# A change to a kernel

A Trainium2 kernel in raw Bass. Each change is traced through the code before it is run; then its result is given, and at the end why.

## The inputs

From the reference program:

~~~python
D_MODEL = 1024
BATCH = 1
SEQ = 256
DEPTH = 1
CHUNK = 64
RNN_WIDTH = 1024
RNN_BLOCKS = 16
RNN_BLOCK_DIM = RNN_WIDTH // RNN_BLOCKS
CONV_WIDTH = 4
LRU_C = 8.0
FOX_HEADS = 16
FOX_HEAD_DIM = 64
FOX_WIDTH = FOX_HEADS * FOX_HEAD_DIM
QUERY_BLOCK = 128
N_BRANCHES = 2
IN_COLS = 2 * RNN_WIDTH + 3 * FOX_WIDTH + FOX_HEADS + N_BRANCHES * D_MODEL
N_EXPERTS = 32
TOP_K = 4
D_FF = 1024
SWIGLU_LIMIT = 7.0
SWIGLU_ALPHA = 1.702
RMS_EPS = 1e-6
kernel_name = "hybrid_rglru_fox_moe_block"
_drawn_inputs = setup_inputs
def setup_inputs(seed: int = 0) -> dict:
    key = jax.random.key(seed)
    ks = jax.random.split(key, 24)
    f32 = jnp.float32
    nrm = lambda k, shape, scale: jax.random.normal(k, shape, f32) * scale
    u = jax.random.uniform(ks[9], (RNN_WIDTH,), f32, 0.9, 0.999)
    sig_l = u ** (1.0 / LRU_C)
    lru_lambda = jnp.log(sig_l) - jnp.log1p(-sig_l)
    return {
        "x": nrm(ks[0], (BATCH, SEQ, D_MODEL), 1.0),
        "g_mix": 1.0 + nrm(ks[1], (D_MODEL,), 0.02),
        "w_in": nrm(ks[2], (D_MODEL, IN_COLS), D_MODEL ** -0.5),
        "conv_w": nrm(ks[3], (CONV_WIDTH, RNN_WIDTH), CONV_WIDTH ** -0.5),
        "conv_b": nrm(ks[4], (RNN_WIDTH,), 0.01),
        "w_rg": nrm(ks[5], (RNN_BLOCKS, RNN_BLOCK_DIM, RNN_BLOCK_DIM), RNN_BLOCK_DIM ** -0.5),
        "b_rg": nrm(ks[6], (RNN_WIDTH,), 0.01),
        "w_ig": nrm(ks[7], (RNN_BLOCKS, RNN_BLOCK_DIM, RNN_BLOCK_DIM), RNN_BLOCK_DIM ** -0.5),
        "b_ig": nrm(ks[8], (RNN_WIDTH,), 0.01),
        "lru_lambda": lru_lambda,
        "b_f": 2.0 + nrm(ks[10], (FOX_HEADS,), 0.1),
        "w_lru_out": nrm(ks[11], (RNN_WIDTH, D_MODEL), RNN_WIDTH ** -0.5),
        "w_fox_out": nrm(ks[12], (FOX_WIDTH, D_MODEL), FOX_WIDTH ** -0.5),
        "w_o": nrm(ks[13], (D_MODEL, D_MODEL), D_MODEL ** -0.5),
        "g_ffn": 1.0 + nrm(ks[14], (D_MODEL,), 0.02),
        "w_router": nrm(ks[15], (D_MODEL, N_EXPERTS), D_MODEL ** -0.5),
        "b_router": nrm(ks[16], (N_EXPERTS,), 0.01),
        "w_gate_up": nrm(ks[17], (N_EXPERTS, D_MODEL, 2 * D_FF), D_MODEL ** -0.5),
        "b_gate_up": nrm(ks[18], (N_EXPERTS, 2 * D_FF), 0.01),
        "w_down": nrm(ks[19], (N_EXPERTS, D_FF, D_MODEL), D_FF ** -0.5),
        "b_down": nrm(ks[20], (N_EXPERTS, D_MODEL), 0.01),
        "g_final": 1.0 + nrm(ks[21], (D_MODEL,), 0.02),
    }
def setup_inputs(seed=0):
    import zlib
    import numpy as np
    out = dict(_drawn_inputs(seed))
    spreads = {}
    factors = {'b_rg': 26.616, 'b_ig': 25.74, 'b_gate_up': 8.0, 'b_down': 8.0, 'g_final': 20.972}
    for name, (base, spread) in spreads.items():
        noise = np.random.default_rng([zlib.crc32(name.encode()), seed]).standard_normal(out[name].shape)
        drawn = base * np.exp(spread * noise) if base else spread * noise
        out[name] = __import__('jax').numpy.asarray(drawn.astype(out[name].dtype))
    for name, factor in factors.items():
        out[name] = (out[name] * factor).astype(out[name].dtype)
    return out
~~~

## The kernel

This version passes the check below. Parts that the changes do not touch are left out, as marked.

~~~python
import math
from contextlib import ExitStack
import numpy as np
import concourse.bass as bass
from concourse import mybir
F32 = mybir.dt.float32
F32R = mybir.dt.float32r
I32 = mybir.dt.int32
ALU = mybir.AluOpType
ACT = mybir.ActivationFunctionType
AX = mybir.AxisListType
P = 128
S, D = 256, 1024
TT = S // P
KT = D // P
HEADS, HD = 16, 64
N_EXP, TOP_K, FF = 32, 4, 1024
CONV = 4
RMS_EPS = 1e-6
LRU_C = 8.0
LIMIT, ALPHA = 7.0, 1.702
MASKED = -1e30
BIG = 3.0e38
CC = 256
CHUNK = 2048
MIX_RING = 5
SLOTS = 64
ROUNDS = S // SLOTS
PAIRS = N_EXP // 2
GU_CHUNKS, DN_CHUNKS = KT, KT // 2
EXP_CHUNKS = GU_CHUNKS + DN_CHUNKS
ALL_CHUNKS = N_EXP * EXP_CHUNKS
C_LRU, C_K, C_Q, C_V, C_LG, C_GL, C_GF, C_WL, C_WF, C_WO = (4 * i for i in range(10))
MIX_CHUNKS = 40
W_IN_COL = {C_LRU: 0, C_K: 3072, C_Q: 2048, C_V: 4096, C_LG: 1024, C_GL: 5136, C_GF: 6160}
F_COL = 5120
assert MIX_CHUNKS % MIX_RING == 0
def together(e0):
    return [(e, c) for lo, hi in ((0, GU_CHUNKS), (GU_CHUNKS, EXP_CHUNKS)) for e in (e0, e0 + 1) for c in range(lo, hi)]
ORDER = together(0) + [(e, c) for e in range(2, N_EXP - 2) for c in range(EXP_CHUNKS)] + together(N_EXP - 2)
PLACE = {ec: q for q, ec in enumerate(ORDER)}
SCRATCH = 1024
N_PLACES = 24
PAIR_AT = [0, 2, 4, 6, 8, 10, 20, 22, 12, 14, 16, 18]
SINGLES = 12
QUAD_AT = [0, 4, 8, 20, 12, 16]
FIRST = [p + i for p in PAIR_AT for i in range(2)]
COMB_AT = 16
QUAD_FROM, QUAD_TO = EXP_CHUNKS * 8, EXP_CHUNKS * (N_EXP - 4)
def plan():
    loads = [(h, 1, FIRST[h % N_PLACES]) for h in range(N_PLACES + SINGLES)]
    for turn, h in enumerate(range(N_PLACES + SINGLES, QUAD_FROM, 2)):
        loads.append((h, 2, PAIR_AT[(turn + SINGLES // 2) % len(PAIR_AT)]))
    for turn, h in enumerate(range(QUAD_FROM, ALL_CHUNKS, 4)):
        p = QUAD_AT[turn % len(QUAD_AT)]
        if h < QUAD_TO:
            loads.append((h, 4, p))
        elif h < ALL_CHUNKS - 2 * DN_CHUNKS:
            loads += [(h, 2, p), (h + 2, 2, p + 2)]
        else:
            loads += [(h + m, 1, p + m) for m in range(4)]
    return loads
LOADS = plan()
BY_HALVES = range(N_PLACES - 4, N_PLACES)
AFTER, COUNT, LOAD_OF, PLACE_OF, TOTAL = [], [], {}, {}, [0] * N_PLACES
_last = {}
for _i, (_h, _n, _p) in enumerate(LOADS):
    AFTER.append(max((_last.get(_p + _m, -1) for _m in range(_n))))
    TOTAL[_p] += 2 if _i in BY_HALVES else 1
    COUNT.append(TOTAL[_p])
    for _m in range(_n):
        _last[_p + _m] = _h + _m
        LOAD_OF[_h + _m], PLACE_OF[_h + _m] = _i, _p + _m
EARLY = {12: 0, 14: 1, 16: 2, 18: 3, 20: 4, 22: 5, 24: 6, 29: 7, 33: 8, 36: 9, 37: 10, 38: 11}
GFIN_PLACE, YO_PLACE = 0, 4
BDN_LOAD = next(i for i, (h, _, _) in enumerate(LOADS) if h >= 12 * EXP_CHUNKS)
NVEC = 72
V_GMIX, V_CONVW, V_CONVB, V_BRG, V_BIG, V_LAM, V_GFFN = 0, 8, 40, 48, 56, 64, 72
def hybrid_block(nc, x, g_mix, w_in, conv_w, conv_b, w_rg, b_rg, w_ig, b_ig, lru_lambda, b_f,
                 w_lru_out, w_fox_out, w_o, g_ffn, w_router, b_router, w_gate_up, b_gate_up,
                 w_down, b_down, g_final, out):
    ctx = ExitStack()
    with ctx:
        def sb(name, shape, dt=F32):
            return ctx.enter_context(nc.sbuf_tensor(name, shape, dt))
        def bank(name):
            return ctx.enter_context(nc.psum_tensor(name, [P, 512], F32))
        def sem(name):
            return ctx.enter_context(nc.semaphore(name))
        def alias(name, shape, dt, at):
            return nc.alloc_sbuf_tensor_at(name, shape, dt, offset=at)
        BUF = 4 * CHUNK
        PADDED = 4 * KT * (S + CONV - 1)
        slab_bytes = 26 * BUF + PADDED
        sb("slab", [P, slab_bytes // 4])
        where = [nc.sbuf_base - slab_bytes]
        def take(n=BUF):
            at = where[0]
            where[0] += n
            return at
        def room(name, n):
            sb(name, [P, n // 4])
            return nc.sbuf_base - n
        in_order = ["spare", "spare2", "spare3", "spare4", "spare5", "spare6", "spare7", "lg", "k", "v", "q", "att", "xc", "mix2",
                    "mix3", "whi0", "r", "i", "whi1", "mix4", "mix0", "hl", "mix1", "lp"]
        place_at = [take(PADDED if n == "lp" else BUF) for n in in_order]
        at = dict(zip(in_order, place_at))
        mix_at = [at[f"mix{i}"] for i in range(MIX_RING)]
        mix = [alias(f"mix{i}", [P, CHUNK], F32, at) for i, at in enumerate(mix_at)]
        whi_at = [at[f"whi{i}"] for i in range(2)]
        w_hi = [alias(f"w_hi{i}", [P, KT, CC], F32R, at) for i, at in enumerate(whi_at)]
# ... lines 112 to 118 left out
        XC = alias("XC", [P, KT, S], F32, xc_at)
        r_at, i_at = at["r"], at["i"]
        R = alias("R", [P, KT, S], F32, r_at)
        I = alias("I", [P, KT, S], F32, i_at)
        y_hi = alias("y_hi", [P, KT, S], F32R, r_at)
        y_lo = alias("y_lo", [P, KT, S], F32R, i_at)
        LG = alias("LG", [P, KT, S], F32, lg_at)
        Q = alias("Q", [P, KT, S], F32, q_at)
        K = alias("K", [P, KT, S], F32, k_at)
        V = alias("V", [P, TT, D], F32, v_at)
        gl_at = take()
        GL = alias("GL", [P, KT, S], F32, gl_at)
        GF = alias("GF", [P, KT, S], F32, lp_at)
        probs_at = at["att"]
        L = alias("L", [P, 2, 3 * P], F32, probs_at)
        PT = alias("PT", [P, 2, 3 * P], F32, probs_at + 4 * 2 * 3 * P)
        bias_at = room("bias", 4 * 512)
        bias = [alias(f"bias{i}", [P, 3 * P], F32, b) for i, b in enumerate((bias_at, probs_at + 2 * 4 * 2 * 3 * P))]
        decay_rows = nc.dram_tensor("decay_rows", [HEADS, 3 * P], F32, kind="Internal").ap()
# ... lines 138 to 152 left out
        def flat(t):
            return t[:, :, :].rearrange("p a b -> p (a b)")
        gate_w = flat(GL)[:, 0:1024].rearrange("p (j o) -> p j o", j=KT)
        wf = flat(V)[:, 0:KT * 2 * HEADS].rearrange("p (k n) -> p k n", k=KT)
# ... lines 157 to 166 left out
        def as_read(t):
            return t.rearrange("q t (m i n) -> q t m i n", m=2, i=4)
        assert [place_at[p] for p in FIRST] == [at[n] for n in (
            "spare", "spare2", "spare3", "spare4", "spare5", "spare6", "spare7", "lg", "k", "v", "q", "att",
            "mix0", "hl", "mix1", "lp",
            "xc", "mix2", "mix3", "whi0", "r", "i", "whi1", "mix4")]
        slot = [alias(f"slot{i}", [P, CHUNK], F32, p) for i, p in enumerate(place_at)]
        pairs = {i: alias(f"pair{i}", [P, 2 * CHUNK], F32, place_at[i]) for i in sorted({p for _, n, p in LOADS if n == 2})}
        quads = {i: alias(f"quad{i}", [P, 4 * CHUNK], F32, place_at[i]) for i in QUAD_AT}
        spill = 8
        yo = slot[YO_PLACE].rearrange("p (t d) -> p t d", t=TT)
        h2T_tail = alias("h2T_tail", [P, 2, S], F32, gl_at + 4 * 512)
        def strips(c):
            return as_read(x2)[:, :, c // 2, :, c % 2 * 64:c % 2 * 64 + 64]
        def h2T_at(k):
            return x_sb[:, k % 2, k // 2 * S:(k // 2 + 1) * S] if k < KT - 2 else h2T_tail[:, k % 2, :]
        bgu = alias("bgu", [P, 512], F32, bias_at)
        combT = flat(x_sb)[:, 512:512 + S]
        gfin_b = slot[GFIN_PLACE][:, 0:D]
        junk = [slot[GFIN_PLACE][:, D:2 * D], yo[:, 1, :]]
        gate = flat(x_sb)[:, 0:512]
        selW = flat(x_sb)[:, 512:1024].rearrange("p (t i n) -> p t i n", t=TT, i=2)
# ... lines 189 to 191 left out
        Y = flat(x_sb)[:, 1536:2048]
# ... lines 193 to 198 left out
        EW = N_EXP + TOP_K
# ... lines 200 to 212 left out
        acc_pair = [ctx.enter_context(nc.psum_tensor(n, [P, 1024], F32)) for n in ("s", "pt")]
# ... lines 214 to 223 left out
        mix_loaded = [sem(f"mix{i}_loaded") for i in range(MIX_RING)]
        loaded = [sem(f"slot{i}_loaded") for i in range(N_PLACES)]
        x_loaded = [sem(f"x{t}_loaded") for t in range(TT)]
        rows_loaded, gatew_loaded, small_loaded, late_loaded = (
# ... lines 228 to 273 left out
        def mixer_chunk_src(c):
            g = c // 4 * 4
            if g == C_V:
                pair, half = divmod(c - g, 2)
                col = W_IN_COL[g] + pair * 2 * CC
                return w_in[half * D // 2:(half + 1) * D // 2, col:col + 2 * CC].rearrange("(k p) n -> p k n", p=P)
            if g in W_IN_COL:
                w, col = w_in, W_IN_COL[g] + (c - g) * CC
            else:
                w, col = {C_WL: w_lru_out, C_WF: w_fox_out, C_WO: w_o}[g], (c - g) * CC
            return w[:, col:col + CC].rearrange("(k p) n -> p k n", p=P)
        @block.sync
        def _(sp):
            for t in range(TT):
                sp.dma_start(x_sb[:, t, :], x[0, t * P:(t + 1) * P, :]).then_inc(x_loaded[t], 16)
            def load_src(e, c, n):
                if c < GU_CHUNKS:
                    rows, i0 = w_gate_up[bass.ds(e, 1), c // 4 * 4 * P:(c // 4 + 1) * 4 * P, :], c % 4
                else:
                    j, i0 = divmod(c - GU_CHUNKS, 2)
                    rows = w_down[bass.ds(e, 1), 4 * j * P:4 * (j + 1) * P, :]
                return rows.rearrange("e (p i) n -> p (e i n)", i=4)[:, i0 * CHUNK:(i0 + n) * CHUNK]
            free_after = {mix_at[i]: (lambda c=MIX_CHUNKS - MIX_RING + i: sp.wait_ge(chunk_done, c + 1)) for i in range(MIX_RING)}
            for name in ("spare", "spare2", "spare3", "spare4", "spare5", "spare6", "spare7"):
# ... lines 298 to 306 left out
            free_after[whi_at[0]] = lambda: sp.wait_ge(chunk_done, MIX_CHUNKS - 1)
            def load_expert(load):
                h, n, p = LOADS[load]
                e, c = ORDER[h]
                if AFTER[load] < 0:
                    free_after[place_at[p]]()
                else:
                    sp.wait_ge(chunk_done, MIX_CHUNKS + AFTER[load] + 1)
                to = {1: slot, 2: pairs, 4: quads}[n][p]
                if n < 4 or c < GU_CHUNKS:
                    sp.dma_start(to[:, :], load_src(e, c, n)).then_inc(loaded[p], 16)
                else:
                    sp.dma_start(to[:, :].rearrange("p (m x) -> p m x", m=2),
                                 w_down[bass.ds(e, 1), :, :].rearrange("e (m p i) n -> p (e m) (i n)", m=2, p=P)).then_inc(loaded[p], 16)
            def load_bias(head):
                if head >= 2:
                    sp.wait_ge(logits_ready, head - 1)
                sp.dma_start(bias[head % 2][:, :], decay_rows[head:head + 1, :].broadcast_to([P, 3 * P])).then_inc(bias_loaded[head % 2], 16)
# ... lines 325 to 330 left out
                                 w_router.rearrange("(m p i) n -> p m (i n)", p=P, i=4)).then_inc(small_loaded, 16)
                    sp.dma_start(brt[:, :], b_router.rearrange("(a n) -> a n", a=1).broadcast_to([P, N_EXP])).then_inc(small_loaded, 16)
                if c in EARLY:
                    load_expert(EARLY[c])
                if c >= MIX_RING:
                    sp.wait_ge(chunk_done, c - MIX_RING + 1)
                if c == 0:
                    for part, landed in enumerate((first_front, mix_loaded[0])):
                        ks = slice(part * KT // 2, (part + 1) * KT // 2)
                        sp.dma_start(mix[0].rearrange("p (k n) -> p k n", k=KT)[:, ks, :], mixer_chunk_src(0)[:, ks, :]).then_inc(landed, 16)
                    continue
                sp.dma_start(mix[c % MIX_RING].rearrange("p (k n) -> p k n", k=KT // 2 if c // 4 * 4 == C_V else KT),
                             mixer_chunk_src(c)).then_inc(mix_loaded[c % MIX_RING], 16)
                if c == C_V + 3:
                    sp.wait_ge(cum_ready, 1)
                    sp.dma_start(decay_rows[:, 0:P], fz[:, 3, 0:P]).then_inc(decay_stored, 16)
                    sp.dma_start(decay_rows[:, P:], fz[:, 3, :]).then_inc(decay_stored, 16)
                    sp.wait_ge(decay_stored, 32)
                    load_bias(0)
                    load_bias(1)
                elif C_V + 5 <= c < C_V + 3 + HEADS:
                    load_bias(c - (C_V + 3))
                if c == 7:
                    for w, first in ((w_rg, 0), (w_ig, 1)):
                        heads = w.rearrange("(j two) i o -> two i j o", two=2)
                        for h in range(2):
                            o0 = HD * ((first + h) % 2)
                            sp.dma_start(gate_w[HD * h:HD * h + HD, :, o0:o0 + HD], heads[h]).then_inc(gatew_loaded, 16)
            load_expert(len(EARLY))
            sp.wait_ge(logits_ready, HEADS)
            for q in range(4):
                sp.dma_start(bgu[q * N_EXP:(q + 1) * N_EXP, :], b_gate_up[:, q * 512:(q + 1) * 512]).then_inc(late_loaded, 16)
            for load in range(len(EARLY) + 1, BY_HALVES[0]):
                load_expert(load)
            for part in range(2):
                if part == 0:
                    sp.wait_ge(half_chunk, 3)
                else:
                    sp.wait_ge(chunk_done, MIX_CHUNKS)
                for load in BY_HALVES:
                    h, _, p = LOADS[load]
                    cols = slice(part * CHUNK // 2, (part + 1) * CHUNK // 2)
                    sp.dma_start(slot[p][:, cols], load_src(*ORDER[h], 1)[:, cols]).then_inc(loaded[p], 16)
            for load in range(BY_HALVES[-1] + 1, len(LOADS) - 1):
                if load == BDN_LOAD:
                    sp.wait_ge(selw_ready, 1)
                    for g in range(4):
                        sp.dma_start(bdn[g * N_EXP:(g + 1) * N_EXP, :], b_down[:, g * CC:(g + 1) * CC]).then_inc(late_loaded, 16)
                load_expert(load)
            h, _, p = LOADS[-1]
            sp.wait_ge(chunk_done, MIX_CHUNKS + AFTER[-1] + 1)
            for part, landed in enumerate((loaded[p], end_loaded)):
                cols = slice(part * CHUNK // 2, (part + 1) * CHUNK // 2)
                sp.dma_start(slot[p][:, cols], load_src(*ORDER[h], 1)[:, cols]).then_inc(landed, 16)
            sp.wait_ge(chunk_done, MIX_CHUNKS + max(_last[GFIN_PLACE], _last[GFIN_PLACE + 3]) + 1)
            sp.dma_start(gfin_b, g_final.rearrange("(a n) -> a n", a=1).broadcast_to([P, D])).then_inc(norm_loaded, 16)
            sp.wait_ge(flag_ready, 1)
            over = sp.value_load(flag_i[0:1, 0:1], min_val=0, max_val=1)
            with sp.If(over > 0):
                sp.wait_ge(chunk_done, MIX_CHUNKS + ALL_CHUNKS)
                with sp.Fori(1, ROUNDS) as r:
                    with sp.Fori(0, N_EXP) as e:
                        for c in range(EXP_CHUNKS):
                            sp.wait_ge(chunk_done, r * ALL_CHUNKS + e * EXP_CHUNKS + (MIX_CHUNKS + c - EXP_CHUNKS + 1))
                            sp.dma_start(slot[spill + c][:, :], load_src(e, c, 1)).then_inc(loaded[spill + c], 16)
            sp.end_ifs()
            for n, (t, h) in enumerate(((0, 0), (0, 1), (1, 0))):
                sp.wait_ge(final_ready, n + 1)
                sp.dma_start(out[0, t * P:(t + 1) * P, h * 512:(h + 1) * 512],
                             yo[:, t, h * 512:(h + 1) * 512]).then_inc(out_stored, 16)
            sp.wait_ge(out_stored, 16 * TT * 2)
        @block.gpsimd
        def _(g):
            steps = [0]
            def link(ins):
                steps[0] += 1
                ins.then_inc(gp_step, 1)
                g.wait_ge(gp_step, steps[0])
            link(g.memset(ident[:, :], 0.0))
            g.affine_select(out=ident[:, :], in_=ident[:, :], compare_op=ALU.not_equal, fill=1.0, base=0,
                            pattern=[[-1, P]], channel_multiplier=1).then_inc(ident_ready, 1)
            link(g.memset(pick[:, :], 0.0))
# ... lines 413 to 431 left out
            g.wait_ge(first_hi_rear, 1)
            g.tensor_tensor(w_lo[0][:, KT // 2:, :], mix[0][:, CHUNK // 2:].rearrange("p (k n) -> p k n", k=KT // 2),
                            w_hi[0][:, KT // 2:, :].bitcast(F32), ALU.subtract).then_inc(first_lo_back, 1)
            for head in range(HEADS):
# ... lines 436 to 447 left out
        def _(act):
            steps = [0]
            def link(ins):
                steps[0] += 1
                ins.then_inc(act_step, 1)
                act.wait_ge(act_step, steps[0])
# ... lines 454 to 471 left out
            def evac(c):
# ... lines 473 to 475 left out
                if g == C_V:
                    if j % 2:
                        for t in range(TT):
                            act.activation(V[:, t, (j - 1) * CC:(j + 1) * CC], v_banks[j // 2][t][:, :], ACT.Identity).then_inc(act_evac, 1)
                    return
                elif g == C_LRU:
                    dst = lru_pad[:, 2 * j:2 * j + 2, CONV - 1:]
# ... lines 483 to 485 left out
            def split(c):
                act.wait_ge(mix_loaded[c % MIX_RING], 16 * (c // MIX_RING + 1))
                if c >= 2:
                    act.wait_ge(chunk_done, c - 1)
                act.activation(w_hi[c % 2][:, :, :], mix[c % MIX_RING].rearrange("p (k n) -> p k n", k=KT),
                               ACT.Identity).then_inc(hi_ready, 1)
            def after_chunk(c):
                if c + 2 < MIX_CHUNKS:
                    split(c + 2)
                if c < C_WL:
                    evac(c)
            def first_tap(c):
                act.wait_ge(preset, 3)
                act.wait_ge(act_evac, c + 1)
                for j in (2 * c, 2 * c + 1):
                    act.activation(XC[:, j, :], lru_pad[:, j, 0:S], ACT.Identity, scale=vec[:, V_CONVW + j:V_CONVW + j + 1],
                                   bias=vec[:, V_CONVB + j:V_CONVB + j + 1]).then_inc(tap_ready, 1)
# ... lines 503 to 554 left out
            for s in range(HEADS + 2):
# ... lines 556 to 564 left out
                if s < HEADS:
                    act.wait_ge(logits_ready, s + 1)
                    for q, (lo, hi) in enumerate(((0, P), (P, 3 * P))):
                        n = 2 * (s % 2) + q
                        act.activation(L[:, s % 2, lo:hi], L[:, s % 2, lo:hi], ACT.Exp, scale=1 / math.sqrt(HD),
                                       bias=stat[:, 8 + n:9 + n], accum_out=stat[:, 12 + n:13 + n]).then_inc(exp_ready, 1)
                if s % 2 == 0 and s >= 4:
                    j = s // 2 - 2
                    act.wait_ge(o_psum, 2 * j + 2)
# ... lines 574 to 644 left out
            def hg_copy(p):
                act.wait_ge(gathered, p * 2 + 1)
                for k in range(KT // 2):
                    ins = act.activation(hg[:, k, :, :], ga[:, k * P:(k + 1) * P].rearrange("p (i s) -> p i s", i=2), ACT.Identity,
                                         scale=gain[:, k // 4, k % 4:k % 4 + 1])
                ins.then_inc(hga_ready, 1)
            def sigmoid_of(n, to=sig):
                act.wait_ge(gate_ready, n + 1)
                act.activation(to[:, :], gate, ACT.Sigmoid, scale=ALPHA).then_inc(sig_ready, 1)
            def actT_copy(n, to=actT, src=pj[0]):
                act.wait_ge(act_transposed, n + 1)
                act.activation(to, src[:, :].rearrange("p (j h s) -> p j h s", h=2, s=SLOTS), ACT.Identity).then_inc(actT_ready, 1)
            def selWT_copy(p, src=pj[1]):
                act.wait_ge(selw_transposed, p + 1)
                act.activation(selWT, src[:, :].rearrange("p (i n) -> p i n", i=2), ACT.Identity).then_inc(selwt_ready, 1)
            def Y_copy(n, chunks=None):
                act.wait_ge(chunk_done, n * EXP_CHUNKS + (MIX_CHUNKS + EXP_CHUNKS) if chunks is None else chunks)
                act.activation(Y, gb[:, :], ACT.Identity).then_inc(y_ready, 1)
            def first_copy(j, ready):
                for k in (2 * j, 2 * j + 1):
                    ins = act.activation(hg[:, k, :, :], quarter_bank[j][:, k % 2 * P:(k % 2 + 1) * P].rearrange("p (i s) -> p i s", i=2),
                                         ACT.Identity, scale=gain[:, k // 4, k % 4:k % 4 + 1])
                    ins.then_inc(ready, 1)
# ... lines 668 to 738 left out
        def _(dve):
            v = nc.vector
            steps = [0]
            def link(ins):
                steps[0] += 1
                ins.then_inc(dve_step, 1)
                dve.wait_ge(dve_step, steps[0])
# ... lines 746 to 755 left out
            for half in range(2):
                cols = slice(half * 512, (half + 1) * 512)
                v.tensor_scalar(xs[:, 0, cols], x_sb[:, 0, cols], stat[:, 4:5], None, ALU.mult).then_inc(xs_ready, 1)
            dve.wait_ge(rms_ready, 2)
            v.reciprocal(stat[:, 5:6], stat[:, 3:4]).then_inc(tile1_scale, 1)
# ... lines 761 to 808 left out
            def half_log1p_start(e, y, w, q):
                link(v.tensor_scalar(w, e, 2.0, None, ALU.add))
                link(v.reciprocal(w, w))
                link(v.tensor_tensor(y, e, w, ALU.mult))
                link(v.tensor_tensor(w, y, y, ALU.mult))
                link(v.tensor_scalar(q, w, 1.0 / 15.0, None, ALU.mult))
            def half_log1p_end(y, w, q):
                for k in (13, 11, 9, 7, 5, 3):
                    link(v.scalar_tensor_tensor(q, q, 1.0 / k, w, ALU.add, ALU.mult))
                link(v.scalar_tensor_tensor(q, q, 1.0, y, ALU.add, ALU.mult))
            def decay(j):
                dve.wait_ge(ri_ready, 4 * j + 2)
                v.tensor_scalar(R[:, j, :], R[:, j, :], lam[:, 0, j:j + 1], None, ALU.mult).then_inc(loga_ready, 1)
# ... lines 822 to 861 left out
            def merge_lru(c):
                dve.wait_ge(branch_gates, 2)
                dve.wait_ge(chunk_done, C_WL + c + 1)
                v.tensor_tensor(mg[:, 2 * c:2 * c + 2, :], pj[c % 2][:, :].rearrange("p (a s) -> p a s", a=2),
                                GL[:, 2 * c:2 * c + 2, :], ALU.mult).then_inc(dve_evac, 1)
# ... lines 867 to 951 left out
            def build_onehot(p):
                v.tensor_copy(onehot[:, :, :].rearrange("p (i h) s -> p i h s", i=2),
                              half_pick[:, bass.ds(p * 2, 2), :].unsqueeze(3).broadcast_to([P, 2, 2, SLOTS])).then_inc(onehot_ready, 1)
            split_lower(C_WO + 1)
            link(v.memset(lg[:, :, 0:TOP_K], BIG))
# ... lines 957 to 963 left out
            def add_last(t):
                v.tensor_tensor(strips(3)[:, t, :, :].rearrange("q i n -> q n i"),
                                x_sb[:, t, 3 * CC:].rearrange("q (n i) -> q n i", i=4),
                                pj[1 - t][:, t * CC:(t + 1) * CC].rearrange("q (n i) -> q n i", i=4), ALU.add).then_inc(x2_last, 1)
            def copy_h2T(t):
                dve.wait_ge(h2T_psum, 4 + 2 * t)
                cols = slice(t * P, (t + 1) * P)
                v.tensor_copy(h2T_tail[:, :, cols], acc[1][1][:, :].rearrange("p (a b) -> p a b", a=2)[:, :, cols]).then_inc(h2T_last, 1)
            def sum_squares(t):
                dve.wait_ge(sumsq2, TT * 3 + t + 1)
                v.tensor_reduce(stat[:, 20 + t:21 + t], stat[:, 48 + 4 * t:52 + 4 * t], AX.X, ALU.add).then_inc(sumsq2_ready, 1)
            def rms_inverse(t):
                dve.wait_ge(rms2, t + 1)
                link(v.reciprocal(stat[:, 26 + t:27 + t], stat[:, 22 + t:23 + t]))
            def logits(t):
                dve.wait_ge(router_psum, t + 1)
                link(v.scalar_tensor_tensor(lg[:, t, TOP_K:], (ga, gb)[t][:, 0:N_EXP], stat[:, 26 + t:27 + t],
                                            brt[:, :], ALU.mult, ALU.add))
                link(v.max(top8[:, t, :], lg[:, t, :]))
            def mask(t):
                link(v.match_replace(rep[:, t, :], top8[:, t, :], lg[:, t, :], -BIG))
                v.tensor_tensor(msk[:, t, :], rep[:, t, TOP_K:], lg[:, t, TOP_K:], ALU.not_equal).then_inc(mask_ready, 1)
            def negate_top(t):
                v.tensor_scalar(stat[:, 30 + t:31 + t], top8[:, t, TOP_K:TOP_K + 1], -1.0, None, ALU.mult).then_inc(neg_top, 1)
            def positions(t):
                dve.wait_ge(mask_ready, t + 1)
                dve.wait_ge(pos_psum, t + 1)
                link(v.scalar_tensor_tensor(pos[:, t, :], pos_at[t], 1.0, msk[:, t, :], ALU.add, ALU.mult))
# ... lines 992 to 1002 left out
            def combine_weights():
                dve.wait_ge(exp_top, TT)
                link(v.tensor_tensor(expw[:, :, :], expw[:, :, :], msk[:, :, :], ALU.mult))
                link(v.reduce_sum(stat[:, 32:34], expw[:, :, :], AX.X))
                link(v.reciprocal(stat[:, 34:36], stat[:, 32:34]))
                v.tensor_tensor(comb, expw[:, :, :], stat[:, 34:36].unsqueeze(2).broadcast_to([P, TT, N_EXP]), ALU.mult).then_inc(comb_ready, 1)
                dve.wait_ge(comb_ready, 1)
            def find_overflow():
                dve.wait_ge(maxT_psum, 1)
                link(v.reduce_max(flag[0:1, 0:1], po[0:1, 0:P], AX.X))
                link(v.tensor_scalar(flag[0:1, 1:2], flag[0:1, 0:1], float(SLOTS) + 0.5, None, ALU.is_gt))
                v.tensor_copy(flag_i[0:1, 0:1], flag[0:1, 1:2]).then_inc(flag_ready, 1)
            def select(p, t):
                for i in range(2):
                    e = 2 * p + i
                    ins = v.tensor_scalar(sel[:, t, i, :], iota[:, 0, :], pos[:, t, e:e + 1], stat[:, 26 + t:27 + t], ALU.is_equal,
                                          ALU.mult)
                return ins
            def build_sel(p):
                select(p, 0)
                select(p, 1).then_inc(sel_ready, 1)
            def weigh_sel(p):
                for t in range(TT):
                    for i in range(2):
                        e = 2 * p + i
                        ins = v.tensor_scalar(selW[:, t, i, :].rearrange("p (u s) -> p u s", u=2), iota[:, :, :], pos[:, t, e:e + 1],
                                              comb[:, t, e:e + 1], ALU.is_equal, ALU.mult)
                ins.then_inc(selw_ready, 1)
            def build_sel_at(p, marks):
                v.tensor_tensor(sel, iota[:, :, :].unsqueeze(1).broadcast_to([P, TT, 2, SLOTS]),
                                pos[:, :, bass.ds(p * 2, 2)].unsqueeze(3).broadcast_to([P, TT, 2, SLOTS]),
                                ALU.is_equal).then_inc(marked, 1)
                dve.wait_ge(marked, marks + 1)
                v.tensor_tensor(sel.rearrange("p t i s -> p t (i s)"), sel.rearrange("p t i s -> p t (i s)"),
                                stat[:, 26:28].unsqueeze(2).broadcast_to([P, TT, P]), ALU.mult).then_inc(sel_ready, 1)
            def weigh_sel_at(p, marks):
                wide = [P, 2, 2, SLOTS]
                halves = [selW[:, t, :, :].rearrange("p i (u s) -> p i u s", u=2) for t in range(TT)]
                for t in range(TT):
                    v.tensor_tensor(halves[t], iota[:, :, :].unsqueeze(1).broadcast_to(wide),
                                    pos[:, t, bass.ds(p * 2, 2)].unsqueeze(2).unsqueeze(3).broadcast_to(wide),
                                    ALU.is_equal).then_inc(marked, 1)
                dve.wait_ge(marked, marks + 3)
                for t in range(TT):
                    ins = v.tensor_tensor(halves[t], halves[t],
                                          comb[:, t, bass.ds(p * 2, 2)].unsqueeze(2).unsqueeze(3).broadcast_to(wide), ALU.mult)
                ins.then_inc(selw_ready, 1)
            def hg_copy(p):
                dve.wait_ge(gathered, p * 2 + 2)
                v.tensor_tensor(hg[:, KT // 2:, :, :].rearrange("p i e s -> p i (e s)"),
                                gb[:, :].rearrange("p (i n) -> p i n", i=4),
                                gain[:, 1, :].unsqueeze(2).broadcast_to([P, KT // 2, P]), ALU.mult).then_inc(hgb_ready, 1)
            def glu_of(n, chunks=None, sig=sig):
                dve.wait_ge(chunk_done, n * EXP_CHUNKS + (MIX_CHUNKS + GU_CHUNKS) if chunks is None else chunks)
                v.tensor_scalar(gate, pj[0][:, :], LIMIT, None, ALU.min).then_inc(gate_ready, 1)
                v.tensor_scalar(up, pj[1][:, :], LIMIT, -LIMIT, ALU.min, ALU.max).then_inc(up_ready, 1)
                dve.wait_ge(gate_ready, n + 1)
                dve.wait_ge(sig_ready, n + 1)
                v.tensor_tensor(gate, gate, sig[:, :], ALU.mult).then_inc(glu_ready, 1)
                dve.wait_ge(up_ready, n + 1)
                dve.wait_ge(glu_ready, n + 1)
                v.scalar_tensor_tensor(up, up, 1.0, gate, ALU.add, ALU.mult).then_inc(act_ready, 1)
# ... lines 1065 to 1076 left out
            def first_copy(j, ready):
                v.tensor_tensor(hg[:, 2 * j:2 * j + 2, :, :].rearrange("p k i s -> p k (i s)"),
                                quarter_bank[j][:, 0:2 * P].rearrange("p (k n) -> p k n", k=2),
                                gain[:, j // 2, j % 2 * 2:j % 2 * 2 + 2].unsqueeze(2).broadcast_to([P, 2, P]), ALU.mult).then_inc(ready, 1)
# ... lines 1081 to 1123 left out
            def inverse(t):
                return v.reciprocal(stat[:, 44 + t:45 + t], stat[:, 64 + t:65 + t])
            def final(t, h):
                cols = slice(h * 512, (h + 1) * 512)
                v.scalar_tensor_tensor(yo[:, t, cols], acc[t][h][:, :], stat[:, 44 + t:45 + t], gfin_b[:, cols],
                                       ALU.mult, ALU.mult).then_inc(final_ready, 1)
            def mean_of_half(t, half):
                return v.tensor_scalar(stat[:, 72 + t:73 + t], half, 1.0 / D, RMS_EPS, ALU.mult, ALU.add)
# ... lines 1132 to 1147 left out
        def _(pe):
            mm = nc.tensor.matmul
            pe.wait_ge(ident_ready, 1)
            def stay_awake(count, to=pj[1]):
                for _ in range(count):
                    mm(to[:, 0:P], ident[:, :], ident[:, :], start=True, stop=True)
# ... lines 1154 to 1167 left out
            def transpose_vectors():
                pe.wait_ge(rows_loaded, 96)
                for i in range(4):
                    nc.tensor.transpose(ga[:, NVEC + 2 * i:NVEC + 2 * i + 2], g2[:, :].rearrange("m (n i) -> m i n", i=4)[:, i, :], ident[0:2, 0:2])
                nc.tensor.transpose(ga[:, 0:NVEC], rows[0:NVEC, :], ident[0:NVEC, 0:NVEC]).then_inc(vec_psum, 1)
            def free_pj(c):
                if c - 2 >= C_WL:
                    pe.wait_ge(dve_evac, c - 1 - C_WL)
                elif c >= 2:
                    pe.wait_ge(act_evac, {C_V + 1: C_V, C_V + 2: C_V, C_V + 3: C_V, C_V + 4: C_V + 2}.get(c, c - 1))
# ... lines 1178 to 1197 left out
            def chunk(c):
# ... lines 1199 to 1207 left out
                for a, k in order:
                    if a == 0 and k == KT // 2:
                        pe.wait_ge(lo_back_ready, c)
                    if c == C_WO and a == 0 and (k % 2 == 0 or k == KT - 1):
                        pe.wait_ge(m_hi_ready, k // 2 + 1 + k // (KT - 1))
                        pe.wait_ge(m_lo_ready, k // 2 + 1 + k // (KT - 1))
                    for n, (w, x_) in enumerate(((w_hi[b], a_hi), (w_hi[b], a_lo), (w_lo[r], a_hi))):
                        if g == C_WO:
                            lhs, rhs = x_[:, k, a * P:(a + 1) * P], w[:, k, :]
                        else:
                            lhs, rhs = w[:, k, a * P:(a + 1) * P], x_[:, k, :]
                        to = gb[:, 0:S] if c == C_WF + 3 and a else pj[b][:, a * S:(a + 1) * S]
                        last = mm(to, lhs, rhs, start=(k == 0 and n == 0 and (a == 0 or c != C_WO)), stop=(k == KT - 1 and n == 2),
                                  skip_group_check=(c == C_WO))
                    if c == C_WF + 3 and (a, k) == (0, KT - 1):
                        last.then_inc(half_chunk, 1)
                last.then_inc(chunk_done, 1)
            def first_chunk():
                front, rear = range(0, KT // 2), range(KT // 2, KT)
                def product(w, x_, k, first=False, end=False):
                    for a in range(2):
                        last = mm((pj[0], gb)[a][:, 0:S], w[0][:, k, a * P:(a + 1) * P], x_[:, k, :], start=first, stop=end)
                    return last
                transpose_vectors()
                pe.wait_ge(vec_ready, 1)
# ... lines 1233 to 1262 left out
            def forget_product():
                pe.wait_ge(hT32_ready, KT)
                pe.wait_ge(vec_ready, 2)
                pe.wait_ge(small_loaded, 64)
                for k in range(KT):
                    r0 = k % 4 * 2 * HEADS
                    last = mm(pt[r0:r0 + 2 * HEADS, 0:S], wf[:, k, :], hT32[:, k, :], start=(k < 4), stop=(k >= 4))
                last.then_inc(f_psum, 1)
            def sum_f_parts():
                pe.wait_ge(f_parts_ready, 1)
                pe.wait_ge(pick_ready, 1)
                mm(po[0:2 * HEADS, 0:S], pick[:, 0:2 * HEADS], f_parts, start=True, stop=True).then_inc(f_psum, 1)
# ... lines 1275 to 1291 left out
            for s in range(HEADS + 2):
                if s < HEADS and s % 2 == 0:
                    if s % 4 == 0:
                        pe.wait_ge(act_evac, C_Q + s // 4 + 1)
# ... lines 1296 to 1311 left out
                if 1 <= s <= HEADS:
# ... lines 1313 to 1317 left out
                    last.then_inc(pt_psum, 1)
                if s >= 3 and s % 2:
                    j = (s - 3) // 2
                    pe.wait_ge(pt_ready, 2 * j + 2)
# ... lines 1322 to 1340 left out
            def x2_transpose(c, tiles=range(TT)):
                pe.wait_ge(dve_evac, C_WO - C_WL + c // 2 + 2)
                if c >= 2:
                    pe.wait_ge(x2_last, tiles[0] + 1)
                for j in range(2):
                    for t in tiles:
                        last = nc.tensor.transpose(acc[c // 2][c % 2][:, j * S + t * P:j * S + (t + 1) * P],
                                                   x2[:, t, (2 * c + j) * P:(2 * c + j + 1) * P], ident[:, :])
                last.then_inc(h2T_psum, 1)
            def route(c, t):
                for k in (2 * c, 2 * c + 1):
                    last = mm((ga, gb)[t][:, 0:N_EXP], h2T_at(k)[:, t * P:(t + 1) * P], wr[:, k, :], start=(k == 0),
                              stop=(k == KT - 1))
                return last
            def last_chunk():
                b, r = (MIX_CHUNKS - 1) % 2, (MIX_CHUNKS - 1) % MIX_RING
                pe.wait_ge(lo_front_ready, MIX_CHUNKS)
                free_pj(MIX_CHUNKS - 1)
                for t in range(TT):
                    for k in range(KT):
                        if t == 0 and k == KT // 2:
                            pe.wait_ge(lo_back_ready, MIX_CHUNKS - 1)
                        if t == 0 and k == KT - 2:
                            pe.wait_ge(h2T_ready, 2)
                            route(0, 0)
                            route(1, 0)
                        if t == 1 and k == 3:
                            x2_transpose(2, (0,))
                            x2_transpose(3, (0,))
                        if t == 1 and k == KT - 1:
                            pe.wait_ge(h2T_ready, 3)
                            route(2, 0)
                            pe.wait_ge(h2T_last, 1)
                            route(3, 0).then_inc(router_psum, 1)
                        for n, (w, x_) in enumerate(((w_hi[b], y_hi), (w_hi[b], y_lo), (w_lo[r], y_hi))):
                            last = mm(pj[b - t][:, t * CC:(t + 1) * CC], x_[:, k, t * P:(t + 1) * P], w[:, k, :],
                                      start=(k == 0 and n == 0), stop=(k == KT - 1 and n == 2))
                        if k == (KT - 1, KT // 2 - 1)[t]:
                            last.then_inc(half_chunk, 1)
# ... lines 1380 to 1402 left out
            def transpose_max():
                pe.wait_ge(maxp_ready, 1)
                nc.tensor.transpose(po[0:1, 0:P], stat[:, 36:37], ident[:, :]).then_inc(maxT_psum, 1)
            def add_residual(t, h):
                mm(acc[t][h][:, :], ident[:, :], as_read(x2)[:, t, h, :, :].rearrange("q i n -> q n i"), start=False, stop=True,
                   skip_group_check=True)
            def gather_half(b):
                for k in range(b * KT // 2, (b + 1) * KT // 2):
                    for t in range(TT):
                        last = mm((ga, gb)[b][:, k % 4 * P:(k % 4 + 1) * P], x2[:, t, k * P:(k + 1) * P], sel[:, t, :, :],
                                  start=(t == 0), stop=(t == TT - 1))
                last.then_inc(gathered, 1)
            def gate_up_bias(i, start=True):
                for b in range(2):
                    half = slice(b * 2 * N_EXP, (b + 1) * 2 * N_EXP)
                    mm(pj[b][:, :], onehot[half, 2 * i:2 * i + 2, :].rearrange("p h s -> p (h s)"), bgu[half, :], start=start,
                       stop=False, skip_group_check=not start)
            def gate_up(i, chunk_at, pair=None, between=None):
                if pair != 0:
                    gate_up_bias(i)
                for c in range(GU_CHUNKS):
                    w = chunk_at(c)
                    if between:
                        between(c)
                    if pair == 0 and c == 3:
                        gather_tile(2, 1)
                        gather_tile(3, 1)
                    if pair == 0 and c % 4 < 2:
                        pe.wait_ge(first_by_act, c // 2 + c % 2 + 1)
                    elif pair == 0 and c % 2 == 0:
                        pe.wait_ge(first_by_dve, c // 4 + 1)
                    if pair == 0 and c == 2:
                        pe.wait_ge(late_loaded, 64)
                        pe.wait_ge(onehot_ready, 1)
                        gate_up_bias(0, start=False)
                    if c == KT // 2 and pair:
                        pe.wait_ge(hgb_ready, pair)
                    for q in range(4):
                        h = SLOTS * (q % 2)
                        last = mm(pj[q // 2][h:h + SLOTS, :], hg[:, c, i, :], w[:, q * 512:(q + 1) * 512],
                                  start=(pair == 0 and c == 0), stop=(c == GU_CHUNKS - 1), skip_group_check=(pair == 0))
                    last.then_inc(chunk_done, 1)
            def transpose_selW(to=pj[1]):
                for i in range(2):
                    for t in range(TT):
                        last = nc.tensor.transpose(to[:, (i * TT + t) * P:(i * TT + t + 1) * P], selW[:, t, i, :], ident[:, :])
                last.then_inc(selw_transposed, 1)
            def transpose_act(to=pj[0]):
                for j in range(4):
                    last = nc.tensor.transpose(to[:, j * P:(j + 1) * P],
                                               up.rearrange("p (r i) -> p i r", i=4)[:, j, :], ident[:, :])
                last.then_inc(act_transposed, 1)
            def transpose_comb():
                for t in range(TT):
                    for g in range(4):
                        last = mm(pj[1][g * N_EXP:(g + 1) * N_EXP, t * P:(t + 1) * P], comb[:, t, :], ident[:, :], start=True, stop=True)
                last.then_inc(combT_psum, 1)
            def add_down_bias():
                for step in range(2):
                    for t, g in ((0, step), (0, step + 2), (1, 1 - step), (1, 3 - step)):
                        rows_g = slice(g * N_EXP, (g + 1) * N_EXP)
                        mm(acc[t][g // 2][:, g % 2 * CC:(g % 2 + 1) * CC], combT[rows_g, t * P:(t + 1) * P], bdn[rows_g, :],
                           start=False, stop=True, skip_group_check=True).then_inc(combT_psum, 1)
                    pe.wait_ge(combT_psum, 5 + 4 * step)
            def down(i, chunk_at, actT=actT, to=gb, which=range(DN_CHUNKS), second_half=None):
                for c in which:
                    w = chunk_at(GU_CHUNKS + c)
                    for a in range(2):
                        f = 2 * c + a
                        if second_half and f == KT - 1:
                            second_half()
                        for q in range(2):
                            h = SLOTS * q
                            last = mm(to[h:h + SLOTS, :], actT[:, f % 4, f // 4, :],
                                      w[:, a * D + q * 512:a * D + (q + 1) * 512], start=(f == 0), stop=(f == KT - 1))
                    last.then_inc(chunk_done, 1)
            def scatter(i, t, first=False, Y=Y, signal=None):
                for q in range(2):
                    h = SLOTS * q
                    last = mm(acc[t][q][:, :], selWT[h:h + SLOTS, i, t * P:(t + 1) * P], Y[h:h + SLOTS, :],
                              start=first, stop=True, skip_group_check=True)
                    if signal and q == 0:
                        last.then_inc(signal, 1)
                last.then_inc(scattered, 1)
            def gather_tile(j, t):
                for k in (2 * j, 2 * j + 1):
                    last = mm(quarter_bank[j][:, k % 2 * P:(k % 2 + 1) * P], x2[:, t, k * P:(k + 1) * P], sel[:, t, :, :],
                              start=(t == 0 and k % 2 == 0), stop=(t == TT - 1), skip_group_check=True)
                if t == TT - 1:
                    last.then_inc(gathered_early if j < 2 else gathered, 1)
            pe.wait_ge(sel_first, 1)
            gather_tile(0, 0)
            gather_tile(2, 0)
            pe.wait_ge(mask_ready, 2)
            mm(pos_at[1], tri, msk[:, 1, :], start=False, stop=True).then_inc(pos_psum, 1)
            gather_tile(1, 0)
            gather_tile(3, 0)
            pe.wait_ge(sel_ready, 1)
            gather_tile(0, 1)
            gather_tile(1, 1)
            def chunk_of(n, c):
                h = PLACE[n, c]
                load = LOAD_OF[h]
                if h == LOADS[load][0]:
                    pe.wait_ge(loaded[PLACE_OF[h]], 16 * COUNT[load])
                first, n_halves, p = LOADS[load]
                return {1: slot, 2: pairs, 4: quads}[n_halves][p][:, bass.ts(h - first, CHUNK)]
            def early_transposes(c):
                if c == 2:
                    pe.wait_ge(act_ready, 1)
                    transpose_act(pt)
                if c == 4:
                    pe.wait_ge(flag_ready, 1)
                    pe.wait_ge(selw_ready, 1)
                    transpose_selW(po)
            gate_up(0, lambda c: chunk_of(0, c), 0)
            pe.wait_ge(sel_ready, 2)
            gather_half(0)
            transpose_max()
            pe.wait_ge(gate_ready, 1)
            pe.wait_ge(up_ready, 1)
            gate_up(1, lambda c: chunk_of(1, c), between=early_transposes)
            pe.wait_ge(actT_ready, 1)
            down(0, lambda c: chunk_of(0, c), actT_first)
            pe.wait_ge(act_ready, 2)
            transpose_act()
            pe.wait_ge(y_ready, 1)
            gather_half(1)
            pe.wait_ge(selwt_ready, 1)
            for t in range(TT):
                scatter(0, t, True)
            pe.wait_ge(actT_ready, 2)
            pe.wait_ge(hgb_ready, 1)
            down(1, lambda c: chunk_of(1, c))
            for n in range(2, N_EXP - 1):
                p, i = divmod(n, 2)
                def chunk_at(c):
                    return chunk_of(n, c)
                if i == 0:
                    pe.wait_ge(hga_ready, p)
                    pe.wait_ge(onehot_ready, p + 1)
                else:
                    pe.wait_ge(selwt_ready, p + 1)
                gate_up(i, chunk_at, p if i == 0 else None)
                if p + 1 < PAIRS:
                    if i == 0:
# ... lines 1549 to 1563 left out
                pe.wait_ge(actT_ready, n + 1)
                if i == 1 and p + 1 < PAIRS:
                    pe.wait_ge(hgb_ready, p + 1)
                if n == COMB_AT:
# ... lines 1568 to 1593 left out
            with pe.If(over > 0):
                with pe.Fori(1, ROUNDS) as r:
                    with pe.Fori(0, PAIRS) as p:
# ... lines 1597 to 1603 left out
                        for i in range(2):
                            n = r * N_EXP + p * 2 + i
                            def chunk_at(c):
                                pe.wait_ge(loaded[spill + c], n * 16 + 16 * (TOTAL[spill + c] - N_EXP + 1))
                                return slot[spill + c][:, :]
                            gate_up(i, chunk_at)
                            pe.wait_ge(act_ready, n + 1)
# ... lines 1611 to 1621 left out
_INS = ["x", "g_mix", "w_in", "conv_w", "conv_b", "w_rg", "b_rg", "w_ig", "b_ig", "lru_lambda", "b_f", "w_lru_out",
        "w_fox_out", "w_o", "g_ffn", "w_router", "b_router", "w_gate_up", "b_gate_up", "w_down", "b_down", "g_final"]
def kernel(**inputs):
# ... lines 1625 to 1628 left out
    for name in _INS:
        a = np.ascontiguousarray(inputs[name])
        arrays[f"in_{name}"] = a
        args.append(nc.dram_tensor(f"in_{name}", a.shape, mybir.dt.from_np(a.dtype), kind="ExternalInput").ap())
    out = nc.dram_tensor("out_0", inputs["x"].shape, F32, kind="ExternalOutput").ap()
    hybrid_block(nc, *args, out)
    r = run_bass_kernel_spmd(nc, [arrays], core_ids=[0])
    return r.results[0]["out_0"]
~~~

## The check

Each version is built for the chip and then run in the instruction-level simulator with its race detector on. The run must end, and the outputs must be finite and agree with the reference within bounds. A version can fail by a data race, a semaphore race, a deadlock, NaN or inf, wrong values, a read of memory that it has not written, or a refusal by the build. The simulator fills memory that was never written with NaN and refuses most reads of bytes that still belong to an earlier tile.

## Change 1, to the kernel above

~~~diff
--- before.py
+++ after.py
@@ -66,7 +66,7 @@
 _last = {}
 for _i, (_h, _n, _p) in enumerate(LOADS):
     AFTER.append(max((_last.get(_p + _m, -1) for _m in range(_n))))
-    TOTAL[_p] += 2 if _i in BY_HALVES else 1
+    TOTAL[_p] += 1 if _i not in BY_HALVES else 2 * (_i in BY_HALVES[::2])
     COUNT.append(TOTAL[_p])
     for _m in range(_n):
         _last[_p + _m] = _h + _m
@@ -367,10 +367,11 @@
                     sp.wait_ge(half_chunk, 3)
                 else:
                     sp.wait_ge(chunk_done, MIX_CHUNKS)
-                for load in BY_HALVES:
+                for load in BY_HALVES[::2]:
                     h, _, p = LOADS[load]
                     cols = slice(part * CHUNK // 2, (part + 1) * CHUNK // 2)
-                    sp.dma_start(slot[p][:, cols], load_src(*ORDER[h], 1)[:, cols]).then_inc(loaded[p], 16)
+                    sp.dma_start(pairs[p][:, :].rearrange("p (c x) -> p c x", c=2)[:, :, cols],
+                                 load_src(*ORDER[h], 2).rearrange("p (c x) -> p c x", c=2)[:, :, cols]).then_inc(loaded[p], 16)
             for load in range(BY_HALVES[-1] + 1, len(LOADS) - 1):
                 if load == BDN_LOAD:
                     sp.wait_ge(selw_ready, 1)
@@ -1503,7 +1504,7 @@
             def chunk_of(n, c):
                 h = PLACE[n, c]
                 load = LOAD_OF[h]
-                if h == LOADS[load][0]:
+                if h == LOADS[load][0] and load not in BY_HALVES[1::2]:
                     pe.wait_ge(loaded[PLACE_OF[h]], 16 * COUNT[load])
                 first, n_halves, p = LOADS[load]
                 return {1: slot, 2: pairs, 4: quads}[n_halves][p][:, bass.ts(h - first, CHUNK)]
~~~

### Trace

1. The hunks.
 - Hunk 1: `TOTAL[_p]` adds 2 for loads 20 and 22, 0 for loads 21 and 23, and 1 elsewhere. It feeds `COUNT` and the overflow wait.
 - Hunk 2: the SP loop runs over loads 20 and 22 and writes `pairs[p]` with two chunks' half columns in one DMA, incrementing `loaded[p]`.
 - Hunk 3: `chunk_of` drops the wait for loads 21 and 23.

2. Places. `FIRST` from `PAIR_AT` is 0..11, 20, 21, 22, 23, 12, 13, 14, 15, 16, 17, 18, 19. `BY_HALVES` is range(20, 24), so loads 20..23 go to places 16, 17, 18, 19. In `in_order` these are r, i, whi1, mix4. Each is taken with BUF bytes in sequence, so 16/17 and 18/19 are adjacent. Only the last place, lp, has another size.

3. Do `pairs[16]` and `pairs[18]` exist? Two-chunk loads run over h = 36, 38, .., 94, which is 30 turns with index `(turn + 6) % 12`. All twelve members of `PAIR_AT` occur, 16 and 18 among them. Each is `[P, 2 * CHUNK]` at `place_at[i]`, so its chunk 1 is exactly slot 17 or slot 19.

4. Source. `together(0)` puts (0,0..7), (1,0..7), (0,8..11), (1,8..11) at h = 0..23. `ORDER[20]` is (1,8): j=0, i0=0, columns 0:4096 of a 4*1024 row block. The former load 21, (1,9), took i0=1, columns 2048:4096, which is the second half of that range. `ORDER[22]` is (1,10): j=1, i0=0, and (1,11) is again its second half. After the split both sides are [128, 2, 1024]. The SBUF partition stays in dim 0; the middle step of 2048 elements stays inside the 4096-element row, as the Trainium skill's DMA page requires. Both sides are F32, so nothing is cast on the SP queue.

5. Does the first part write bytes still being read? Part 0 writes columns 0:1024 of places 16..19 after `half_chunk` >= 3. The increments are `C_WF + 3`, then `last_chunk` at t=0,k=7 and t=1,k=3. With 256 columns per k, columns 0:1024 are k=0..3 of `y_hi`, `y_lo` and `w_hi[1]`, and of ring buffer 39 % 5 = 4. Those reads precede the third increment on PE, whose matmuls complete in order. Part 1 writes 1024:2048 after `chunk_done` reaches 40. The middle dimension steps a whole CHUNK, so `cols` chooses the same half in both places. The byte set under each wait equals the one the four old DMAs covered; whi1 and mix4 are likewise split at k=4.

6. Counts. `loaded[16]` gets two DMAs of 16, and `COUNT[20]` = 2 gives a wait for 32. Can part 1's early increments fill the count before part 0 lands? The wait is for the full 32, and no third DMA on that semaphore is issued before PE's later `chunk_done`, so 32 means both landed. `loaded[18]` and `COUNT[22]` behave the same.

7. The dropped waits. PE calls `down(1, lambda c: chunk_of(1, c))` with c = 0..3, hence h = 20, 21, 22, 23. At h=21 the wait for `loaded[16]` >= 32 is already behind it on the same queue; it covers slot 17, since both DMAs cover both places. At h=23 the wait for `loaded[18]` does this. The returned operand is `slot[17][:, 0:CHUNK]`, the bytes written through `pairs[16]`.

8. Reuse. The next pair load on place 16 has `AFTER` = max(20, 21) = 21, so it waits `chunk_done` >= 40 + 22, past the PE read of slot 17. The next on 18 waits past h=23. `_last` is untouched.

9. Later counts on places 17 and 19. Quad turns 70 and 71 (h=376, 380) split into singles at places 12..15 and 16..19. Place 17's `TOTAL` goes 0 to 1 at h=381, and the one DMA brings its semaphore to 16, matching `COUNT`. Place 19 gets the last load: its first half increments `loaded[19]` to 16, matching 1; the other half goes to `end_loaded`. Would a stale 3 hang PE there? The formula recomputes it, so no.

10. Overflow: for r=1, p=0, i=0, n=32 and the wait is 16*(TOTAL+1), the next increment on any place 8..19. It follows the new totals.

11. Deadlock: SP issues fewer DMAs under unchanged waits, and part 1 needs only `chunk_done` 40. The final section and parts of `last_chunk` are left out and are not relied on.

12. Forecast: no fault found. The riskiest access is PE's read of slot 17 without its own wait; `pe.wait_ge(loaded[PLACE_OF[h]], 16 * COUNT[load])` at h=20, for 32, closes it. The version should pass.

Verdict before the run: it passes the check (chance of passing: 95 in 100).

### Result

The version read memory that it had not written, or went out of bounds.

~~~text
RuntimeError: Attempt to read data for sbuf tensor slot16_99 (id: 71) accessed memory that's potentially conflicting with
  - pair16_115 (line 91, 
~~~

## Trying a fix

The message names `slot16_99` (id 71) as the tensor read and `pair16_115` as the conflicting one; "line 91" is on the latter's entry, where the text is cut. In the changed SP loop, load 20 writes through `pairs[16]` and load 22 through `pairs[18]`. `chunk_of` still sees n = 1 in `LOADS[20]`, picks `slot`, and `down(1, ...)` reads h = 20 as `slot[16]`. The bytes and the count agree, but they now belong to `pair16`, and the simulator refuses a read under the older name. The `sp.dma_start(pairs[p]...` line set this off. h = 21, 22 and 23 make the same slip with `slot[17]`, `slot[18]` and `slot[19]`. The reader must name the tensor last written. Writing through slots would need separate DMAs and undo the merge, so `chunk_of` is the place.

~~~diff
--- before.py
+++ after.py
@@ -1508,4 +1508,6 @@
                     pe.wait_ge(loaded[PLACE_OF[h]], 16 * COUNT[load])
                 first, n_halves, p = LOADS[load]
+                if load in BY_HALVES:
+                    return pairs[p - p % 2][:, bass.ts(p % 2, CHUNK)]
                 return {1: slot, 2: pairs, 4: quads}[n_halves][p][:, bass.ts(h - first, CHUNK)]
             def early_transposes(c):
~~~

Places 16, 17, 18 and 19 give `pairs[16]` chunks 0 and 1, then `pairs[18]` chunks 0 and 1, so all four reads use the written tensor at unchanged addresses. Counts, waits and SBUF total stay the same. Later loads write and read under one name. The remaining risk is a race report that the first error hid, from the strided two-chunk write beside reads of the rear halves of `y_hi` and `y_lo`; its byte set equals the old one, so passing is likely. Chance of passing: 88 in 100.

The patched version passed the check.

The run confirms that the four reads pass once they name `pairs[16]` and `pairs[18]`; the patched version was not run on a chip. The patch quiets the check: addresses, waits and bytes moved are those of the failing version. It gives up no overlap and no part of the merge. The race that the forecast feared did not show. All four reads share the one `return`, and the printed code shows no other place to mend.

## Why change 1 failed

The deciding rule is the check's own: most reads of bytes that still belong to an earlier tile are refused. Here it applies to two tensors made over one address by `alias(...)`. In the passing kernel these loads were written as `slot[p][:, cols]` and read as `slot`, so writer and reader agreed.

Only the checker objects: a DMA's full 16 means that its data has landed, as the Trainium skill's DMA page states, and the wait for 32 is the full 16 of both DMAs, so PE would read the intended bytes. No chip run shows this.

The trace in hindsight. Step 7 went wrong. It wrote that the operand is "`slot[17][:, 0:CHUNK]`, the bytes written through `pairs[16]`" and closed there, having put writer and reader under different names in one sentence. It assumed that equal addresses and a sufficient wait make the read legal, without testing the stated refusal of bytes that belong to another tile. It also looked only at the two chunks whose wait was dropped, while h = 20 and h = 22, whose waits remain, are read under the wrong name too.

Step 12 then closed the riskiest access with a semaphore wait, which orders the accesses and leaves the name mismatch untouched. Steps 5, 6 and 8, on the bytes, the counts and the reuse, hold. Step 3 leaves out the later two-chunk loads, of h = 336 to 374, which does not change its conclusion.

To carry over. When a change makes a write or a read use another alias of the same SBUF bytes, compare the tensor name of each read with that of the last write to those bytes, since this simulator refuses most reads under an alias other than the one last written, even when address and wait are right.
